# Moving the low-part subtractions of the down-projection weights from GpSimd to the Vector engine

A Trainium2 kernel in raw Bass, reviewed for correctness before it was run.

## The reference

~~~python
import math
import jax
import jax.numpy as jnp
from jax import lax
import numpy as np
D_MODEL = 1024
BATCH = 1
SEQ = 1024
DEPTH = 1
DEC_BATCH = 8
DEC_SEQ = 4
PAST_LEN = 4096
PAGE_SIZE = 128
LRU_WIDTH = 768
LRU_BLOCKS = 12
LRU_BLOCK = LRU_WIDTH // LRU_BLOCKS
CONV_W = 4
RG_C = 8.0
SSM_WIDTH = 512
SSM_GROUP = 16
SSM_GROUPS = SSM_WIDTH // SSM_GROUP
SSM_STATE = 64
ATTN_HEADS = 12
HEAD_DIM = 64
ATTN_WIDTH = ATTN_HEADS * HEAD_DIM
DILATED_GROUPS = ((128, 1), (512, 4), (2048, 16))
W_MAX = max(w for w, _ in DILATED_GROUPS)
Q_BLOCK = 128
N_BRANCH = 3
D_FF = 4 * D_MODEL
IN_COLS = LRU_WIDTH + SSM_WIDTH + 3 * ATTN_WIDTH + N_BRANCH * D_MODEL
SPLITS = (LRU_WIDTH, LRU_WIDTH + SSM_WIDTH, LRU_WIDTH + SSM_WIDTH + ATTN_WIDTH,
          LRU_WIDTH + SSM_WIDTH + 2 * ATTN_WIDTH, LRU_WIDTH + SSM_WIDTH + 3 * ATTN_WIDTH)
RMS_EPS = 1e-6
NEG_INF = -1e30
kernel_name = 'hybrid_rglru_s5_dilated_attn_decode_step'
def rms_norm(x, g):
    xf = x.astype(jnp.float32)
    y = xf * lax.rsqrt(jnp.mean(xf * xf, axis=-1, keepdims=True) + RMS_EPS)
    return (y * g.astype(jnp.float32)).astype(x.dtype)
def _linear_combine(e1, e2):
    a1, b1 = e1
    a2, b2 = e2
    return a1 * a2, a2 * b1 + b2
def _complex_combine(e1, e2):
    ar1, ai1, br1, bi1 = e1
    ar2, ai2, br2, bi2 = e2
    return (ar1 * ar2 - ai1 * ai2, ar1 * ai2 + ai1 * ar2,
            ar2 * br1 - ai2 * bi1 + br2, ar2 * bi1 + ai2 * br1 + bi2)
def rglru_branch(xa, conv_state, h0, conv_w, conv_b, wr, br, wi, bi, lam):
    B, T, _ = xa.shape
    xe = jnp.concatenate([conv_state.astype(xa.dtype), xa], axis=1)
    xc = conv_b.astype(jnp.float32) + sum(conv_w[i].astype(jnp.float32) * xe[:, i:i + T].astype(jnp.float32)
                                          for i in range(CONV_W))
    new_conv = xe[:, T:]
    xb = xc.reshape(B, T, LRU_BLOCKS, LRU_BLOCK)
    r = jax.nn.sigmoid(jnp.einsum('btnc,ncd->btnd', xb, wr.astype(jnp.float32)) + br).reshape(B, T, LRU_WIDTH)
    i_g = jax.nn.sigmoid(jnp.einsum('btnc,ncd->btnd', xb, wi.astype(jnp.float32)) + bi).reshape(B, T, LRU_WIDTH)
    log_a = -RG_C * jax.nn.softplus(-lam.astype(jnp.float32)) * r
    a = jnp.exp(log_a)
    mult = jnp.sqrt(jnp.maximum(-jnp.expm1(2.0 * log_a), 0.0))
    b = mult * (i_g * xc)
    b = b.at[:, 0].add(a[:, 0] * h0.astype(jnp.float32))
    _, h = lax.associative_scan(_linear_combine, (a, b), axis=1)
    return h.astype(xa.dtype), new_conv, h[:, -1]
def s5_branch(u, s0_re, s0_im, lam_re, lam_im, log_dt, b_re, b_im, c_re, c_im, d_skip, glu_w, glu_b):
    B, T, _ = u.shape
    ug = u.astype(jnp.float32).reshape(B, T, SSM_GROUPS, SSM_GROUP)
    lr = lam_re.astype(jnp.float32)
    li = lam_im.astype(jnp.float32)
    dt = jnp.exp(log_dt.astype(jnp.float32))[:, None]
    mag = jnp.exp(lr * dt)
    ang = li * dt
    ab_re = mag * jnp.cos(ang)
    ab_im = mag * jnp.sin(ang)
    den = lr * lr + li * li
    f_re = ((ab_re - 1.0) * lr + ab_im * li) / den
    f_im = (ab_im * lr - (ab_re - 1.0) * li) / den
    br_ = b_re.astype(jnp.float32)
    bi_ = b_im.astype(jnp.float32)
    bb_re = f_re[..., None] * br_ - f_im[..., None] * bi_
    bb_im = f_re[..., None] * bi_ + f_im[..., None] * br_
    bu_re = jnp.einsum('btgc,gnc->btgn', ug, bb_re)
    bu_im = jnp.einsum('btgc,gnc->btgn', ug, bb_im)
    s0r = s0_re.astype(jnp.float32)
    s0i = s0_im.astype(jnp.float32)
    bu_re = bu_re.at[:, 0].add(ab_re * s0r - ab_im * s0i)
    bu_im = bu_im.at[:, 0].add(ab_re * s0i + ab_im * s0r)
    a_re = jnp.broadcast_to(ab_re, (1, T) + ab_re.shape)
    a_im = jnp.broadcast_to(ab_im, (1, T) + ab_im.shape)
    _, _, s_re, s_im = lax.associative_scan(_complex_combine, (a_re, a_im, bu_re, bu_im), axis=1)
    y = (jnp.einsum('btgn,gcn->btgc', s_re, c_re.astype(jnp.float32))
         - jnp.einsum('btgn,gcn->btgc', s_im, c_im.astype(jnp.float32))
         + d_skip.astype(jnp.float32) * ug)
    z = jax.nn.gelu(y.reshape(B, T, SSM_WIDTH))
    gl = z @ glu_w.astype(jnp.float32) + glu_b.astype(jnp.float32)
    out = gl[..., :SSM_WIDTH] * jax.nn.sigmoid(gl[..., SSM_WIDTH:])
    return out.astype(u.dtype), s_re[:, -1], s_im[:, -1]
def _from_sub(a, T):
    B, d, nb, qb = a.shape[:4]
    rest = a.shape[4:]
    a = a.reshape((B, d, nb * qb) + rest)
    a = jnp.moveaxis(a, 1, 2)
    return a.reshape((B, nb * qb * d) + rest)[:, :T]
def dilated_window_attention(q, k_new, v_new, k_past, v_past):
    B, T, H, Dh = q.shape
    P = k_past.shape[1]
    front = jnp.zeros((B, W_MAX - P, H, Dh), q.dtype)
    k_all = jnp.concatenate([front, k_past.astype(q.dtype), k_new], axis=1)
    v_all = jnp.concatenate([front, v_past.astype(q.dtype), v_new], axis=1)
    scale = HEAD_DIM ** -0.5
    outs, maxes, dens = [], [], []
    for w, d in DILATED_GROUPS:
        n_back = w // d
        n_q = -(-T // d)
        qb = min(Q_BLOCK, n_q)
        n_blk = -(-n_q // qb)
        n_q_pad = n_blk * qb
        t_pad = n_q_pad * d - T
        qg = jnp.pad(q, ((0, 0), (0, t_pad), (0, 0), (0, 0))).reshape(B, n_q_pad, d, H, Dh)
        qg = jnp.moveaxis(qg, 2, 1).reshape(B, d, n_blk, qb, H, Dh)
        def to_sub(a):
            a = jnp.pad(a[:, W_MAX - w:], ((0, 0), (0, t_pad), (0, 0), (0, 0)))
            a = a.reshape(B, n_back + n_q_pad, d, H, Dh)
            return jnp.moveaxis(a, 2, 1)
        idx = jnp.arange(n_blk)[:, None] * qb + jnp.arange(qb + n_back)[None, :]
        kb = to_sub(k_all)[:, :, idx]
        vb = to_sub(v_all)[:, :, idx]
        s = jnp.einsum('brnqhc,brnkhc->brnhqk', qg, kb, preferred_element_type=jnp.float32) * scale
        qq = jnp.arange(qb)[:, None]
        kk = jnp.arange(qb + n_back)[None, :]
        band = (kk >= qq) & (kk <= qq + n_back)
        res = jnp.arange(d)[:, None, None]
        key_ok = idx[None] * d + res >= w - min(w, P)
        mask = band[None, None, None] & key_ok[:, :, None, None, :]
        s = jnp.where(mask[None], s, NEG_INF)
        m = jnp.max(s, axis=-1, keepdims=True)
        p = jnp.exp(s - m)
        den = jnp.sum(p, axis=-1)
        den_t = jnp.moveaxis(den, -1, -2)
        o = jnp.einsum('brnhqk,brnkhc->brnqhc', p, vb.astype(jnp.float32)) / den_t[..., None]
        outs.append(_from_sub(o, T))
        maxes.append(_from_sub(jnp.moveaxis(m[..., 0], -1, -2), T))
        dens.append(_from_sub(den_t, T))
    m_all = jnp.stack(maxes, axis=0)
    m_top = jnp.max(m_all, axis=0, keepdims=True)
    alpha = jnp.stack(dens, axis=0) * jnp.exp(m_all - m_top)
    o_all = jnp.stack(outs, axis=0)
    out = jnp.sum(alpha[..., None] * o_all, axis=0) / jnp.sum(alpha, axis=0)[..., None]
    return out.astype(q.dtype)
def decoder_layer(x, conv_state, lru_state, ssm_re, ssm_im, k_past, v_past, lp):
    B, T, _ = x.shape
    h = rms_norm(x, lp['norm_pre_mix'])
    proj = h @ lp['w_in']
    xa, u, q, k, v, gates = jnp.split(proj, SPLITS, axis=-1)
    q = q.reshape(B, T, ATTN_HEADS, HEAD_DIM)
    k = k.reshape(B, T, ATTN_HEADS, HEAD_DIM)
    v = v.reshape(B, T, ATTN_HEADS, HEAD_DIM)
    ya, new_conv, new_lru = rglru_branch(xa, conv_state, lru_state, lp['conv_w'], lp['conv_b'],
                                         lp['lru_wr'], lp['lru_br'], lp['lru_wi'], lp['lru_bi'], lp['lru_lambda'])
    yb, new_re, new_im = s5_branch(u, ssm_re, ssm_im, lp['ssm_lambda_re'], lp['ssm_lambda_im'], lp['ssm_log_dt'],
                                   lp['ssm_b_re'], lp['ssm_b_im'], lp['ssm_c_re'], lp['ssm_c_im'], lp['ssm_d'],
                                   lp['glu_w'], lp['glu_b'])
    yc = dilated_window_attention(q, k, v, k_past, v_past).reshape(B, T, ATTN_WIDTH)
    g = jax.nn.sigmoid(gates.astype(jnp.float32)).reshape(B, T, N_BRANCH, D_MODEL)
    merged = (g[:, :, 0] * (ya @ lp['w_proj_a']).astype(jnp.float32)
              + g[:, :, 1] * (yb @ lp['w_proj_b']).astype(jnp.float32)
              + g[:, :, 2] * (yc @ lp['w_proj_c']).astype(jnp.float32))
    x = x + rms_norm(merged.astype(x.dtype) @ lp['w_out'], lp['norm_post_mix'])
    h2 = rms_norm(x, lp['norm_pre_mlp'])
    ff = jnp.square(jax.nn.relu(h2 @ lp['mlp_w1'])) @ lp['mlp_w2']
    x = x + rms_norm(ff, lp['norm_post_mlp'])
    return x, new_conv, new_lru, new_re, new_im, k, v
def setup_inputs(seed: int = 0) -> dict:
    key = jax.random.key(seed)
    ks = jax.random.split(key, 40)
    f32 = jnp.float32
    def nrm(k, shape, scale):
        return jax.random.normal(k, shape, f32) * scale
    w_buf = min(W_MAX, PAST_LEN)
    u_lru = jax.random.uniform(ks[20], (DEPTH, LRU_WIDTH), f32, 0.9, 0.999)
    p_lru = u_lru ** (1.0 / RG_C)
    lru_lambda = jnp.log(p_lru) - jnp.log1p(-p_lru)
    lam_im_base = math.pi * jnp.arange(SSM_STATE, dtype=f32)
    return {
        'x_prompt': nrm(ks[0], (BATCH, SEQ, D_MODEL), 1.0),
        'x_sample': nrm(ks[1], (DEC_BATCH, DEC_SEQ, D_MODEL), 1.0),
        'state_conv': nrm(ks[2], (DEPTH, DEC_BATCH, CONV_W - 1, LRU_WIDTH), 1.0),
        'state_lru': nrm(ks[3], (DEPTH, DEC_BATCH, LRU_WIDTH), 0.5),
        'state_ssm_re': nrm(ks[4], (DEPTH, DEC_BATCH, SSM_GROUPS, SSM_STATE), 0.1),
        'state_ssm_im': nrm(ks[5], (DEPTH, DEC_BATCH, SSM_GROUPS, SSM_STATE), 0.1),
        'cache_k': nrm(ks[6], (DEPTH, DEC_BATCH, w_buf, ATTN_HEADS, HEAD_DIM), 1.0),
        'cache_v': nrm(ks[7], (DEPTH, DEC_BATCH, w_buf, ATTN_HEADS, HEAD_DIM), 1.0),
        'norm_pre_mix': 1.0 + nrm(ks[8], (DEPTH, D_MODEL), 0.02),
        'norm_post_mix': 1.0 + nrm(ks[9], (DEPTH, D_MODEL), 0.02),
        'norm_pre_mlp': 1.0 + nrm(ks[10], (DEPTH, D_MODEL), 0.02),
        'norm_post_mlp': 1.0 + nrm(ks[11], (DEPTH, D_MODEL), 0.02),
        'w_in': nrm(ks[12], (DEPTH, D_MODEL, IN_COLS), D_MODEL ** -0.5),
        'conv_w': nrm(ks[13], (DEPTH, CONV_W, LRU_WIDTH), CONV_W ** -0.5),
        'conv_b': nrm(ks[14], (DEPTH, LRU_WIDTH), 0.01),
        'lru_wr': nrm(ks[15], (DEPTH, LRU_BLOCKS, LRU_BLOCK, LRU_BLOCK), LRU_BLOCK ** -0.5),
        'lru_br': nrm(ks[16], (DEPTH, LRU_BLOCKS, LRU_BLOCK), 0.01),
        'lru_wi': nrm(ks[17], (DEPTH, LRU_BLOCKS, LRU_BLOCK, LRU_BLOCK), LRU_BLOCK ** -0.5),
        'lru_bi': nrm(ks[18], (DEPTH, LRU_BLOCKS, LRU_BLOCK), 0.01),
        'lru_lambda': lru_lambda,
        'ssm_lambda_re': -0.5 + nrm(ks[21], (DEPTH, SSM_GROUPS, SSM_STATE), 0.01),
        'ssm_lambda_im': lam_im_base + nrm(ks[22], (DEPTH, SSM_GROUPS, SSM_STATE), 0.01),
        'ssm_log_dt': jax.random.uniform(ks[23], (DEPTH, SSM_GROUPS), f32, math.log(0.001), math.log(0.1)),
        'ssm_b_re': nrm(ks[24], (DEPTH, SSM_GROUPS, SSM_STATE, SSM_GROUP), (2 * SSM_GROUP) ** -0.5),
        'ssm_b_im': nrm(ks[25], (DEPTH, SSM_GROUPS, SSM_STATE, SSM_GROUP), (2 * SSM_GROUP) ** -0.5),
        'ssm_c_re': nrm(ks[26], (DEPTH, SSM_GROUPS, SSM_GROUP, SSM_STATE), (2 * SSM_STATE) ** -0.5),
        'ssm_c_im': nrm(ks[27], (DEPTH, SSM_GROUPS, SSM_GROUP, SSM_STATE), (2 * SSM_STATE) ** -0.5),
        'ssm_d': nrm(ks[28], (DEPTH, SSM_GROUPS, SSM_GROUP), 1.0),
        'glu_w': nrm(ks[29], (DEPTH, SSM_WIDTH, 2 * SSM_WIDTH), SSM_WIDTH ** -0.5),
        'glu_b': nrm(ks[30], (DEPTH, 2 * SSM_WIDTH), 0.01),
        'w_proj_a': nrm(ks[31], (DEPTH, LRU_WIDTH, D_MODEL), LRU_WIDTH ** -0.5),
        'w_proj_b': nrm(ks[32], (DEPTH, SSM_WIDTH, D_MODEL), SSM_WIDTH ** -0.5),
        'w_proj_c': nrm(ks[33], (DEPTH, ATTN_WIDTH, D_MODEL), ATTN_WIDTH ** -0.5),
        'w_out': nrm(ks[34], (DEPTH, D_MODEL, D_MODEL), D_MODEL ** -0.5),
        'mlp_w1': nrm(ks[35], (DEPTH, D_MODEL, D_FF), D_MODEL ** -0.5),
        'mlp_w2': nrm(ks[36], (DEPTH, D_FF, D_MODEL), D_FF ** -0.5),
    }
def reference(x_prompt, x_sample, state_conv, state_lru, state_ssm_re, state_ssm_im, cache_k, cache_v,
              norm_pre_mix, norm_post_mix, norm_pre_mlp, norm_post_mlp, w_in, conv_w, conv_b,
              lru_wr, lru_br, lru_wi, lru_bi, lru_lambda, ssm_lambda_re, ssm_lambda_im, ssm_log_dt,
              ssm_b_re, ssm_b_im, ssm_c_re, ssm_c_im, ssm_d, glu_w, glu_b,
              w_proj_a, w_proj_b, w_proj_c, w_out, mlp_w1, mlp_w2):
    Bp, Tp, _ = x_prompt.shape
    keep = min(W_MAX, Tp)
    xp = x_prompt
    xs = x_sample
    p_conv, p_lru, p_re, p_im, p_k, p_v = [], [], [], [], [], []
    s_conv, s_lru, s_re, s_im, s_k, s_v = [], [], [], [], [], []
    for l in range(DEPTH):
        lp = {
            'norm_pre_mix': norm_pre_mix[l], 'norm_post_mix': norm_post_mix[l],
            'norm_pre_mlp': norm_pre_mlp[l], 'norm_post_mlp': norm_post_mlp[l],
            'w_in': w_in[l], 'conv_w': conv_w[l], 'conv_b': conv_b[l],
            'lru_wr': lru_wr[l], 'lru_br': lru_br[l], 'lru_wi': lru_wi[l], 'lru_bi': lru_bi[l],
            'lru_lambda': lru_lambda[l],
            'ssm_lambda_re': ssm_lambda_re[l], 'ssm_lambda_im': ssm_lambda_im[l], 'ssm_log_dt': ssm_log_dt[l],
            'ssm_b_re': ssm_b_re[l], 'ssm_b_im': ssm_b_im[l], 'ssm_c_re': ssm_c_re[l], 'ssm_c_im': ssm_c_im[l],
            'ssm_d': ssm_d[l], 'glu_w': glu_w[l], 'glu_b': glu_b[l],
            'w_proj_a': w_proj_a[l], 'w_proj_b': w_proj_b[l], 'w_proj_c': w_proj_c[l], 'w_out': w_out[l],
            'mlp_w1': mlp_w1[l], 'mlp_w2': mlp_w2[l],
        }
        zc = jnp.zeros((Bp, CONV_W - 1, LRU_WIDTH), xp.dtype)
        zl = jnp.zeros((Bp, LRU_WIDTH), jnp.float32)
        zs = jnp.zeros((Bp, SSM_GROUPS, SSM_STATE), jnp.float32)
        zk = jnp.zeros((Bp, 0, ATTN_HEADS, HEAD_DIM), xp.dtype)
        xp, c_, h_, r_, i_, k_, v_ = decoder_layer(xp, zc, zl, zs, zs, zk, zk, lp)
        p_conv.append(c_); p_lru.append(h_); p_re.append(r_); p_im.append(i_)
        p_k.append(k_[:, Tp - keep:]); p_v.append(v_[:, Tp - keep:])
        xs, c_, h_, r_, i_, k_, v_ = decoder_layer(xs, state_conv[l], state_lru[l], state_ssm_re[l],
                                                   state_ssm_im[l], cache_k[l], cache_v[l], lp)
        s_conv.append(c_); s_lru.append(h_); s_re.append(r_); s_im.append(i_)
        s_k.append(k_); s_v.append(v_)
    return (xp, xs,
            jnp.stack(p_conv), jnp.stack(p_lru), jnp.stack(p_re), jnp.stack(p_im), jnp.stack(p_k), jnp.stack(p_v),
            jnp.stack(s_conv), jnp.stack(s_lru), jnp.stack(s_re), jnp.stack(s_im), jnp.stack(s_k), jnp.stack(s_v))
_drawn_inputs = setup_inputs
def setup_inputs(seed=0):
    import zlib
    import numpy as np
    out = dict(_drawn_inputs(seed))
    spreads = {}
    factors = {'norm_pre_mix': 2.932,
     'norm_post_mix': 3.8,
     'norm_pre_mlp': 13.931,
     'norm_post_mlp': 17.749,
     'lru_br': 32.686,
     'lru_bi': 25.24,
     'ssm_lambda_re': 14.29,
     'glu_b': 8.0,
     'conv_b': 2.708,
     'ssm_c_re': 3.096,
     'ssm_c_im': 3.199}
    for name, (base, spread) in spreads.items():
        noise = np.random.default_rng([zlib.crc32(name.encode()), seed]).standard_normal(out[name].shape)
        drawn = base * np.exp(spread * noise) if base else spread * noise
        out[name] = jnp.asarray(drawn.astype(out[name].dtype))
    for name, factor in factors.items():
        out[name] = (out[name] * factor).astype(out[name].dtype)
    return out
~~~

## The kernel before

This version passed the check below.

Parts that the change does not touch are left out, as marked.

~~~python
from contextlib import ExitStack
import numpy as np
import concourse.bass as bass
from concourse import mybir
F32 = mybir.dt.float32
F32R = mybir.dt.float32r
ALU = mybir.AluOpType
ACT = mybir.ActivationFunctionType
P = 128
D = 1024
KD = D // P
T = 1024
NB, TS = 8, 4
NS = NB * TS
N = T + NS
NBLK, BLK = 3, (T + NS) // 3
LRU, S5W, AW, DFF = 768, 512, 768, 4096
HEADS, HD = 12, 64
HP = HEADS // 2
CW = 4
G, GC, NST = 32, 16, 64
J = G // 2
L = 8
C = T // L
EPS = 1e-6
W_MAX = 2048
GROUPS = ((128, 1), (512, 4), (2048, 16))
NEAR = 512
NCK = NEAR + (W_MAX - NEAR) // 16 * TS
KT = NCK // P
NK = NCK + NS
HQ = HEADS * TS
MASKED = -1e30
TINY = 2.0 ** -100
SCALE = HD ** -0.5
T_U, T_XA, T_Q, T_K, T_V = S5W // P, LRU // P, HP, HP, HP
T_GATE = 3 * KD
T_IN = T_U + T_XA + T_Q + T_K + T_V + T_GATE
K_B = S5W // P
K_A = K_C = LRU // P
FCH = 4
NCH = DFF // P // FCH
SINGLE, DOUBLE, RESIDENT = 1, 2, 0
PAIRS = ([SINGLE] * (T_IN // 2) + [DOUBLE] * 2 + [DOUBLE] * 2 + [SINGLE] * 4 + [SINGLE] * 4 + [RESIDENT] * 4
         + [SINGLE] * 2 + [SINGLE, SINGLE, DOUBLE, DOUBLE] * (NCH - 1) + [DOUBLE] * 2)
P_GLU = T_IN // 2
P_B = P_GLU + 2
P_A = P_B + 2
P_C = P_A + 4
P_OUT = P_C + 4
P_MLP = P_OUT + 4
USES = [sum(PAIRS[:i]) for i in range(len(PAIRS) + 1)]
STD = 2 * FCH
UPS = list(range(2, NCH))
SUPER = [1, 2, 3, 0]
T_NAMES = ["11", "t1", "t2", "22", "t3", "21", "t4"]
UP_ORDER = [("11", "11"), ("s1", "t1"), ("s2", "t2"), ("s3", "t3"), ("s4", "22"), ("12", "21"), ("22", "t4")]
DOWN_ORDER = [("11", "11"), ("s2", "t2"), ("s3", "t3"), ("22", "t4"), ("s1", "t1"), ("s4", "22"), ("12", "21")]
NP = len(T_NAMES)
E_DOWN = NP * len(UPS)
E_ALL = E_DOWN + 2 * NP * len(SUPER)
SPARE = E_ALL - 1
HALF, QUART = N // 2, N // 4
LAST_P, LAST_B = 4, N // 4
LAST_BANKS = 5
LAST_COLS = [(1, 0), (1, 1), (0, 0), (0, 1)]
OWN_ROWS = [1, 4, 6]
OUT_ORDER = [list(range(KD))] * 2 + [[2, 3, 0, 1, 4, 5, 6, 7]]
OUT_BANKS = 6
OWN_HIGH = KD + 4
UP_HIGH = [1, 2, 4, 5]
AFTER = [[], [], [0], [1, 2], [3], [4, 5], [6], [7]]
R_XA, R_Q, R_K, R_V = 0, T_XA, T_XA + T_Q, T_XA + T_Q + T_K
T_KEEP = T_XA + T_Q + T_K + T_V
# ... lines 75 to 77 left out
TICKS = (2, 5, 7)
NT = len(TICKS)
# ... lines 80 to 84 left out
LRU_TICK, LRU_STEP = 25 * NT + 1, 12
LRU_STEPS = {0: ["conv0"], 1: ["conv1"], 2: ["lru_load"], 3: ["gate_r"], 5: ["gate_s"], 6: ["decay0"], 7: ["decay1"],
             8: ["decay2", "root"], 9: ["gate_i"], 10: ["scan0"], 11: ["scan1", "scan2", "lru_store"]}
QUADS, ROUNDS = NB // 4, HP * NB // 4
S_TICK, S_STEP = 28 * NT, 6
S_STEPS = {0: ["scores"], 1: ["exp", "k_load"], 2: ["p_turn"], 4: ["values"], 5: ["o_turn", "v_load"]}
SIDE = {SIDE0 * NT + _n: [_step] for _n, _step in enumerate(S5_STEPS) if _step}
# ... lines 92 to 103 left out
ON_PE = ("turn", "taps", "states", "out", "gate_r", "gate_s", "gate_i", "v_turn", "scores", "p_turn", "values", "o_turn")
PE_STEPS = [_step for _n in sorted(SIDE) for _step in SIDE[_n] if _step[0] in ON_PE]
K_RING, V_RING = 8, 6
U_DMAS = P // GC + 1
TWO_PI_HI = 6.28125
TWO_PI_MID = float(np.float32(np.floor((2 * np.pi - TWO_PI_HI) * 2 ** 20) / 2 ** 20))
TWO_PI_LO = float(2 * np.pi - TWO_PI_HI - TWO_PI_MID)
ROUND = 1.5 * 2.0 ** 23
GROUPED = []
# ... lines 113 to 117 left out
NG = len(GROUPED)
FIRST = [min(_g for _g in range(NG) if any(_v == _w for _v, _q in GROUPED[_g])) for _w in range(HP)]
LAST = [max(_g for _g in range(NG) if any(_v == _w for _v, _q in GROUPED[_g])) for _w in range(HP)]
MEMBERS = [sum(len(_x) for _x in GROUPED[:_g]) for _g in range(NG + 1)]
V_GRAN, P_GRAN, GRAN = {}, {}, 0
# ... lines 123 to 172 left out
def hybrid_layer(nc, t):
    v, s, pe = nc.vector, nc.scalar, nc.tensor
    with ExitStack() as ctx:
        def sem(name):
            return ctx.enter_context(nc.semaphore(name))
        def sems(name, n):
            return [sem(f"{name}{i}") for i in range(n)]
        def own(name, shape, dt=F32):
            return ctx.enter_context(nc.sbuf_tensor(name, shape, dt))
# ... lines 182 to 193 left out
        ROW = 4 * N
        AREA = 2 * KD * ROW
# ... lines 196 to 225 left out
        QB, KH = 4096, FCH * HALF * 4
# ... lines 227 to 243 left out
        spare = (at("B", 8 * ROW, "spare_hi", [P, KD, P], F32R)[:], at("B", 8 * ROW + QB, "spare_lo", [P, KD, P], F32R)[:])
        def slot(e):
            return spare if e == SPARE else slots[e % 3]
        def sum_of(name):
            return {"s3": "21", "s4": "s1"}.get(name, name)
        def up_source(g, name):
            return q22_odd if name == "22" and g % 2 else q_b[0][sum_of(name)]
        def down_source(u, name):
            return q_b[u][{"s3": "21", "s4": "s2"}.get(name, name)]
        o_t = {"11": stage[:, 0], "22": stage[:, 1]}
# ... lines 254 to 260 left out
        RES_AT = [4 * ROW + k * ROW for k in range(4)] + [12 * ROW + 2 * QB + k * ROW for k in range(2)] + [QB + k * ROW for k in range(2)]
        res_rows = [at("B", off, f"res_y{k}", [P, N]) for k, off in enumerate(RES_AT)]
        h_d = nc.dram_tensor("tmp_h", (NP * len(SUPER), P, FCH * HALF), F32, kind="Internal").ap()
        hp_d = nc.dram_tensor("tmp_hp", (STD, P, N), F32, kind="Internal").ap()
# ... lines 265 to 269 left out
        LAST_ROWS = [1, 3, 5, 7, 0, 2, 4, 6]
        LAST_KEPT = 5 * len(UPS) + 2 * NP * len(SUPER) - 4
# ... lines 272 to 350 left out
        ps = ctx.enter_context(nc.psum_tensor("ps", [P, 8, 512], F32))
# ... lines 352 to 432 left out
        JOB = len(UPS)
        X_OPS = ["11", "22", "t1", "t2", "t3", "21", "t4"]
# ... lines 435 to 446 left out
        def _(sy):
# ... lines 448 to 687 left out
            def down_quad(n, u, name):
                c = (int(name[0]) - 1) * FCH * P + (int(name[1]) - 1) * 2 * P
                to = q_b[u][name].rearrange("p (t c k) -> p t c k", t=2, c=2)
                for a in range(2):
                    first = down_tile(2 * SUPER[n] + a) + 2 * u
# ... lines 693 to 699 left out
            T_DONE = ["22", "t3", "11", "t1", "t2", "21", "t4"]
            LATE_T = ("21", "t4")
# ... lines 702 to 713 left out
            def t_load(j):
                n = NP * SUPER[j // NP] + T_NAMES.index(DOWN_ORDER[j % NP][1])
                past(sy, t_low, j - 1)
                sy.dma_start(t_raw[j % 2][:].rearrange("p k n -> p (k n)"), h_d[n]).then_inc(t_raw_in[j % 2].sem, 16)
# ... lines 718 to 722 left out
            for g in range(len(UPS)):
                if g == 0:
                    past(sy, x_low, NP)
                else:
                    past(sy, w_low, NP * g)
                next_quad(g + 1, "22")
                if g:
                    t_store(g - 1, "21")
                    t_store(g - 1, "t4")
                past(sy, w_sum, 4 * g + 3)
                next_quad(g + 1, "11")
                past(sy, w_low, NP * g + 4)
                next_quad(g + 1, "21")
                past(sy, w_low, NP * g + 6)
                next_quad(g + 1, "12")
                for name in ("22", "t3"):
                    t_store(g, name)
                if g == JOB - 1:
                    past(sy, entry, E_DOWN - 2)
                    for n in range(2):
                        past(sy, t_out[n], 16 * (5, 2)[n] * 2)
                    t_load(0)
                    past(sy, entry, E_DOWN - 1)
                    down_quad(0, 1, "11")
                    t_load(1)
                    down_quad(0, 1, "21")
                    down_quad(0, 1, "22")
                for name in ("11", "t1", "t2"):
                    t_store(g, name)
            past(sy, entry, E_DOWN)
            down_quad(0, 1, "12")
            t_store(JOB - 1, "21")
# ... lines 755 to 771 left out
            JOBS = {1: second_job, 3: lambda: t_stores(JOB + 1)}
            job_load(0)
            for n in range(len(SUPER)):
                for i in range(NP):
# ... lines 776 to 785 left out
                    if n + 1 < len(SUPER):
                        w0, l0 = 4 * len(UPS) + 8 * n, E_DOWN + 2 * NP * n
                        for u in range(2):
                            if i == 2:
                                past(sy, w_sum, w0 + 5 + u)
                                down_quad(n + 1, u, "11")
                            if i == 3:
                                past(sy, w_low, l0 + 2 * 2 + u + 1)
                                down_quad(n + 1, u, "21")
                            if i == 5:
                                past(sy, w_low, l0 + 2 * 3 + u + 1)
                                down_quad(n + 1, u, "22")
                            if i == 6:
                                past(sy, w_low, l0 + 2 * 6 + u + 1)
                                down_quad(n + 1, u, "12")
                    elif i == NP - 1:
                        past(sy, t_low, NP * len(SUPER))
                        past(sy, w_low, E_ALL - 3)
                        for k in range(KD):
                            sy.dma_start(res_rows[k][:], t["x2_d"][:, k]).then_inc(x2_in, 16)
# ... lines 806 to 814 left out
        def _(pool):
# ... lines 816 to 821 left out
            def split(i, b, used, skip=0, to=None):
                pool.wait_ge(*used)
                pool.wait_ge(w_loaded[b], 16 * (i + 1))
                hi, lo = (w.rearrange("p k m -> p (k m)") for w in (to or (w_hi[:, b], w_lo[:, b])))
                pool.tensor_tensor(hi.rearrange("p (a m) -> p a m", a=2), w_raw[:, b].rearrange("p (a m) -> p a m", a=2), zeros[:].unsqueeze(1).broadcast_to([P, 2, KD * P // 2]), ALU.add).then_inc(w_half, 1)
                pool.wait_ge(w_half, 2 * i + (b + 1 - skip))
                pool.tensor_tensor(lo, w_raw[:, b], hi.bitcast(F32), ALU.subtract).then_inc(w_split[b], 1)
            def pair(i, before, uses, skip=0):
                for b in range(2):
# ... lines 831 to 858 left out
            for n in range(4):
                hi, lo = first_w[n]
                pool.wait_ge(o_half, KD + n + 1)
                pool.tensor_tensor(lo[:].rearrange("p k m -> p (k m)"), w_raw[:, n % 2],
                                   hi[:].rearrange("p k m -> p (k m)").bitcast(F32), ALU.subtract).then_inc(w_split[n % 2], 1)
            for i in (2, 3):
                for b in range(2):
                    split(P_MLP + i, b, (mm_ready[b], USES[P_MLP] + (1 if i == 2 else 3)), OWN_HIGH)
            def low(e, src):
                hi, lo = (w.rearrange("p k m -> p (k m)") for w in slot(e))
                past(pool, w_high, e + 1)
                pool.tensor_tensor(lo, src, hi.bitcast(F32), ALU.subtract).then_inc(w_low.sem, 1)
            def total(to, a, b, op):
                pool.tensor_tensor(to, a, b, op).then_inc(w_sum.sem, 1)
            for g in range(len(UPS)):
                q = dict(q_b[0])
                q["22"] = up_source(g, "22")
                e, n = NP * g, 4 * g
                low(e, q["11"])
                past(pool, quad_in[g % 2]["22"], 16 * (g // 2 + 1))
                past(pool, quad_in[0]["21"], 16 * (g + 1))
                past(pool, w_low, e - NP + 5)
                total(q["s1"], q["21"], q["22"], ALU.add)
                past(pool, w_sum, n + 1)
                total(q["s2"], q["s1"], q["11"], ALU.subtract)
                low(e + 1, q["s1"])
                past(pool, w_sum, n + 2)
                total(q["21"], q["11"], q["21"], ALU.subtract)
                low(e + 2, q["s2"])
                past(pool, quad_in[0]["12"], 16 * (g + 1))
                past(pool, w_low, e + 2)
                total(q["s1"], q["12"], q["s2"], ALU.subtract)
                past(pool, w_sum, n + 4)
                low(e + 3, q["21"])
                low(e + 4, q["s1"])
                low(e + 5, q["12"])
                low(e + 6, q["22"])
            def quads_in(eng, n, u, name):
                seen = 0
                if u == 0:
                    seen = 16 * (len(UPS) // 2 if name == "22" else len(UPS))
                elif name == "22":
                    seen = 16 * (len(UPS) // 2)
                past(eng, quad_in[u][name], seen + 32 * (n + 1))
            for n in range(len(SUPER)):
                e, c = E_DOWN + 2 * NP * n, 4 * len(UPS) + 8 * n
                for u in range(2):
                    q = q_b[u]
                    low(e + u, q["11"])
                    quads_in(pool, n, u, "21")
                    quads_in(pool, n, u, "22")
                    past(pool, w_low, e - 2 + u if n else 0)
                    total(q["s1"], q["21"], q["22"], ALU.add)
                    past(pool, w_sum, c + 2 * u + 1)
                    if n == 0 and u == 1:
                        past(pool, entry, E_DOWN)
                    total(q["s2"], q["s1"], q["11"], ALU.subtract)
                past(pool, w_sum, c + 4)
                for u in range(2):
                    low(e + 2 + u, q_b[u]["s2"])
                    total(q_b[u]["21"], q_b[u]["11"], q_b[u]["21"], ALU.subtract)
                past(pool, w_sum, c + 6)
                for u in range(2):
                    low(e + 4 + u, q_b[u]["21"])
                    quads_in(pool, n, u, "12")
                    past(pool, w_low, e + 2 + u + 1)
                    total(q_b[u]["s2"], q_b[u]["12"], q_b[u]["s2"], ALU.subtract)
                past(pool, w_sum, c + 8)
                for i in range(3, NP):
                    for u in range(2):
                        low(e + 2 * i + u, down_source(u, DOWN_ORDER[i][0]))
            pool.wait_ge(x2_in, 16 * KD)
            for q in range(LAST_P):
                for k in range(KD):
                    if not own_row(q, k):
                        n = rows_added(q, k)
                        pool.wait_ge(last_rows, n + 1)
                        y = res_rows[k][:, last_piece(q)]
                        pool.tensor_tensor(y, y, ff_tmp[n % 4], ALU.add).then_inc(y_done, 1)
        @block.scalar
        def _(act):
            step = Steps(act, act_own)
            def squares(n, src, ready):
                for k in range(KD):
                    ready(k)
                    wait(act, n.added, k - 1)
                    s.activation(n.t.sq[:, k % 2], src[:, k], ACT.Square).then_inc(n.sq, 1)
            def root(n):
                act.wait_ge(n.sum, 1)
                s.activation(blocks(n.t.rs[:]), pset(0), ACT.Sqrt, bias=EPS, scale=1.0 / D).then_inc(n.rs, 1)
            def high_parts(n):
                for k in range(KD):
                    act.wait_ge(n.h, k + 1)
                    s.activation(op_hi[:, k], n.t.tmp[:, k % 2], ACT.Copy).then_inc(n.hi, 1)
            def weight_high(i, b):
                act.wait_ge(w_loaded[b], 16 * (i + 1))
                s.activation(w_hi[:, b].rearrange("p k m -> p (k m)"), w_raw[:, b], ACT.Copy).then_inc(w_half, 1)
            squares(n_in, acc, lambda k: act.wait_ge(x_in[k], 16))
            for b in range(2):
                weight_high(0, b)
            root(n_in)
            high_parts(n_in)
            act.wait_ge(lam_a, 1)
            s.activation(sp[:, 1], sp[:, 0], ACT.Exp, scale=-1.0).then_inc(lam_e, 1)
            act.wait_ge(s5_par_in, 48)
            s.activation(s5_t[:, 0], s5_in[:, 2], ACT.Tanh, scale=1.0 / 16).then_inc(a5, 1)
            act.wait_ge(d5p, 1)
            s.activation(s5_t[:, 4], s5_t[:, 2], ACT.Tanh, scale=0.5).then_inc(a5, 1)
            s.activation(s5_t[:, 5], s5_t[:, 3], ACT.Sin).then_inc(a5, 1)
            s.activation(s5_t[:, 6], s5_t[:, 3], ACT.Sin, scale=0.5).then_inc(a5, 1)
# ... lines 969 to 1161 left out
            def mlp_high(q, k):
                act.wait_ge(x2_done, q * KD + k + 1)
                s.activation(mop_hi[:, k, piece(q)], res_p[:, k], ACT.Copy, scale=gains[:, 2, k:k + 1]).then_inc(n_pre.hi, 1)
            def pre_square(q, k):
                x = q * KD + k
# ... lines 1167 to 1203 left out
            def entry_high(e):
                if e == SPARE:
                    past(act, w_low, E_ALL - 2 * NP + 2 * 2 + 2)
                elif e >= 3:
                    past(act, entry, e - 2)
                if e < E_DOWN:
                    g, name = e // NP, UP_ORDER[e % NP][0]
                    src = up_source(g, name)
                    if name[0] == "s":
                        past(act, w_sum, 4 * g + {"s1": 1, "s2": 2, "s3": 3, "s4": 4}[name])
                    else:
                        past(act, quad_in[g % 2 if name == "22" else 0][name], 16 * ((g // 2 if name == "22" else g) + 1))
                else:
                    n, i, u = (e - E_DOWN) // (2 * NP), (e - E_DOWN) // 2 % NP, e % 2
                    name = DOWN_ORDER[i][0]
                    src = down_source(u, name)
                    if name[0] == "s":
                        past(act, w_sum, 4 * len(UPS) + 8 * n + {"s1": 1 + 2 * u, "s2": 2 + 2 * u, "s3": 5 + u, "s4": 7 + u}[name])
                    else:
                        seen = 16 * (len(UPS) // 2 if name == "22" else (0 if u else len(UPS)))
                        past(act, quad_in[u][name], seen + 32 * (n + 1))
                s.activation(slot(e)[0].rearrange("p k m -> p (k m)"), src, ACT.Copy).then_inc(w_high.sem, 1)
            def t_high_part(j):
                past(act, t_raw_in[j % 2], 16 * (j // 2 + 1))
                past(act, entry, E_DOWN + 2 * (j - 1) if j >= 2 else E_DOWN - NP + 2 + j)
                s.activation(down_op[j % 2][0][:].rearrange("p k n -> p (k n)"), t_raw[j % 2][:].rearrange("p k n -> p (k n)"),
                             ACT.Copy).then_inc(t_high.sem, 1)
# ... lines 1231 to 1265 left out
            past(act, x_low, NP)
            for e in range(E_ALL):
                past(act, entry, e + 1 if e < E_ALL - 2 * 2 else 0)
                if e < E_DOWN:
                    g, i = e // NP, e % NP
                    if i < 2:
                        keep(g, ("11", "22")[i], e % 2)
                if e + 3 < E_ALL:
                    entry_high(e + 3)
                if e == E_DOWN - 3:
                    t_high_part(0)
                if e == E_DOWN - 1:
                    t_high_part(1)
                if e >= E_DOWN and e % 2 and (e - E_DOWN) // 2 + 2 < NP * len(SUPER):
                    t_high_part((e - E_DOWN) // 2 + 2)
            def last_square(q, x):
                n = LAST_ROWS[x]
# ... lines 1283 to 1299 left out
        def _(dve):
# ... lines 1301 to 1318 left out
            def normed_parts(n, src, gain):
                for k in range(KD + 1):
# ... lines 1321 to 1324 left out
                    if k:
                        dve.wait_ge(n.hi, k)
                        v.tensor_tensor(op_lo[:, k - 1], n.t.tmp[:, (k - 1) % 2], op_hi[:, k - 1].bitcast(F32),
                                        ALU.subtract).then_inc(n.lo, 1)
# ... lines 1329 to 1627 left out
            for k in range(K_B):
                dve.wait_ge(op_h, k + 1)
                hi, lo = op_hi[:, k].bitcast(F32), op_lo[:, k]
                v.tensor_tensor(lo[:, 0:T].rearrange("p (k t) -> p t k", t=L), glu_src[k][:, 0:T].rearrange("p (t k) -> p t k", t=L),
                                hi[:, 0:T].rearrange("p (k t) -> p t k", t=L), ALU.subtract)
                v.tensor_tensor(lo[:, T:N].rearrange("p (b t) -> p t b", t=TS), glu_src[k][:, T:N].rearrange("p (t b) -> p t b", t=TS),
                                hi[:, T:N].rearrange("p (b t) -> p t b", t=TS), ALU.subtract).then_inc(op_l, 1)
            for n in range(K_B):
                dve.wait_ge(mm_ready[1], USES[P_GLU] + n + 1)
# ... lines 1637 to 1723 left out
            def mlp_low(q, k):
                x = q * KD + k
                dve.wait_ge(n_pre.hi, x + 1)
                v.scalar_tensor_tensor(out=mop_lo[:, k, piece(q)], in0=res_p[:, k], scalar=gains[:, 2, k:k + 1],
                                       in1=mop_hi[:, k, piece(q)].bitcast(F32), op0=ALU.mult,
# ... lines 1729 to 1793 left out
            def x_low_part(name, src):
                past(dve, x_high, X_OPS.index(name) + 1)
                hi, lo = up_op[name]
                v.tensor_tensor(flat(lo), flat(xq[src]), flat(hi).bitcast(F32), ALU.subtract).then_inc(x_low.sem, 1)
            def std_unit(n):
                scaled(n, n % 2, USES[P_MLP] + n // 2)
# ... lines 1800 to 1815 left out
            x_sum("12", "21", "11", ALU.subtract, 7)
            for n in range(5, STD):
                std_unit(n)
            for name, src in (("t3", "22"), ("21", "21"), ("t4", "12")):
                x_low_part(name, src)
            def square_of(x):
                return v.scalar_tensor_tensor(out=x, in0=x, scalar=0.0, in1=x, op0=ALU.max, op1=ALU.mult)
            def t_low_part(j):
                past(dve, t_high, j + 1)
                hi, lo = down_op[j % 2]
                v.tensor_tensor(flat(lo), flat(t_raw[j % 2]), flat(hi).bitcast(F32), ALU.subtract).then_inc(t_low.sem, 1)
            def ps_add(e, g, to, other):
                past(dve, entry, e + 1)
                past(dve, kept_act, 2 * g + 2)
                v.tensor_tensor(four(o_t[to]), four(o_t[other]), banks(e % 2), ALU.add).then_inc(kept_dve.sem, 1)
                past(dve, kept_dve, 5 * g + e % NP - 1)
            for g in range(len(UPS)):
                e, m = NP * g, NP * g
                ps_add(e + 2, g, "12", "11")
                past(dve, t_out[1], 16 * 2 * g)
                ps_add(e + 3, g, "21", "12")
                tt(o_t["12"], o_t["12"], o_t["22"], ALU.add)
                tt(o_t["22"], o_t["22"], o_t["21"], ALU.add)
                square_of(o_t["22"]).then_inc(t_made.sem, 1)
                ps_add(e + 4, g, "12", "12")
                step(square_of(o_t["12"]))
                past(dve, t_made, m + 1)
                v.tensor_tensor(o_t["t3"], o_t["22"], o_t["12"], ALU.subtract).then_inc(t_made.sem, 1)
                ps_add(e + 5, g, "11", "11")
                if g == JOB - 1:
                    t_low_part(0)
                square_of(o_t["11"]).then_inc(t_made.sem, 1)
                past(dve, t_made, m + 3)
                v.tensor_tensor(o_t["t1"], o_t["12"], o_t["11"], ALU.subtract).then_inc(t_made.sem, 1)
                v.tensor_tensor(o_t["t2"], o_t["t3"], o_t["11"], ALU.add).then_inc(t_made.sem, 1)
                ps_add(e + 6, g, "21", "21")
                square_of(o_t["21"]).then_inc(t_made.sem, 1)
                past(dve, t_made, m + 6)
                v.tensor_tensor(o_t["t4"], o_t["21"], o_t["t2"], ALU.subtract).then_inc(t_made.sem, 1)
            t_low_part(1)
            def job(c):
                past(dve, j_in, 16 * 4 * (c + 1))
                n = NP * (JOB + c)
                dve.sem_inc(t_made.sem, 1)
                v.tensor_tensor(o_t["t3"][:], o_t["22"], o_t["12"][:], ALU.subtract).then_inc(t_made.sem, 1)
                past(dve, t_made, n + 2)
                dve.sem_inc(t_made.sem, 1)
                v.tensor_tensor(o_t["t1"][:], o_t["12"][:], o_t["11"], ALU.subtract).then_inc(t_made.sem, 1)
                v.tensor_tensor(o_t["t2"][:], o_t["t3"][:], o_t["11"], ALU.add).then_inc(t_made.sem, 1)
                past(dve, t_made, n + 5)
                dve.sem_inc(t_made.sem, 1)
                v.tensor_tensor(o_t["t4"][:], o_t["21"][:], o_t["t2"][:], ALU.subtract).then_inc(t_made.sem, 1)
            def in_pieces(x, u):
                return x[:, 2 * u:2 * u + 2].rearrange("p m (z n) -> p m z n", z=2)
            def combine(to, a):
                v.tensor_tensor(flat(sums[to]), flat(sums[to]), flat(sums[a]), ALU.add).then_inc(combined.sem, 1)
            K0 = 5 * len(UPS)
            for n in range(len(SUPER)):
                last = n == len(SUPER) - 1
                for i in range(NP - 2 if last else NP):
                    j = NP * n + i
                    if n == 0 and i == 4:
                        for x in range(2):
                            past(dve, t_out[x], 16 * (5, 2)[x] * (JOB + 2))
                    for u in range(2):
                        past(dve, entry, E_DOWN + 2 * j + u + 1)
                        got, to = banks(u).rearrange("p (m z) n -> p m z n", m=2), in_pieces(sums[i], u)
                        if n == 0:
                            v.tensor_copy(to, got).then_inc(kept_dve.sem, 1)
                        else:
                            past(dve, kept_dve, K0 + 2 * (j - NP) + u + 1)
                            v.tensor_tensor(to, to, got, ALU.add).then_inc(kept_dve.sem, 1)
                    if j + 2 < NP * len(SUPER):
                        t_low_part(j + 2)
                    if n == 0 and i in (0, 2):
                        job(i // 2)
                    if last and i:
                        past(dve, kept_dve, K0 + 2 * j + 2)
                        past(dve, combined, i - 1)
                        combine(*((1, 0), (2, 1), (3, 2), (1, 4))[i - 1])
                if last:
                    combine(2, 4)
                    past(dve, combined, NP - 3)
                    combine(5, 1)
                    combine(6, 0)
            def last_sum(q, n):
                i, x = NP - 2 + q // 2, 4 * q + n
                dve.wait_ge(last_mm, x + 1)
                past(dve, combined, NP)
                to = sums[i][:, n, q % 2 * QUART:(q % 2 + 1) * QUART]
                v.tensor_tensor(to, to, ps[:, x % LAST_BANKS, 0:LAST_B], ALU.add).then_inc(last_kept, 1)
            def add_last(q, x):
                n = KD * q + x
                dve.wait_ge(n_ff.sq, n + 1)
                wait(dve, n_ff.added, n)
                if x == 0:
                    v.tensor_copy(sum_ps, ff_sq[x % 4]).then_inc(n_ff.added, 1)
                else:
                    v.tensor_tensor(sum_ps if x < KD - 1 else pre_rstd[:, last_piece(q)], sum_ps, ff_sq[x % 4], ALU.add).then_inc(n_ff.added, 1)
            def last_inverse(q):
                dve.wait_ge(n_ff.rs, q + 1)
                wait(dve, last_rows, KD * q)
                v.reciprocal(rstd_ps, ff_rs).then_inc(n_ff.h, 1)
                dve.wait_ge(n_ff.h, q + 1)
            def last_row(q, k):
                n = rows_added(q, k)
                src = last_acc(q, k)
                dve.wait_ge(last_kept, 4 * q + 4)
                if own_row(q, k):
                    to, y = own_ps, res_rows[k][:, last_piece(q)]
                    step(v.scalar_tensor_tensor(out=to, in0=src, scalar=gains[:, 3, k:k + 1], in1=rstd_ps, op0=ALU.mult, op1=ALU.mult))
                    v.tensor_tensor(y, y, to, ALU.add).then_inc(y_own, 1)
                    dve.wait_ge(y_own, OWN_ROWS.index(k) + 1)
                else:
                    wait(dve, y_done, n - 3)
                    v.scalar_tensor_tensor(out=ff_tmp[n % 4], in0=src, scalar=gains[:, 3, k:k + 1],
                                           in1=rstd_ps, op0=ALU.mult, op1=ALU.mult).then_inc(last_rows, 1)
            past(dve, w_low, E_ALL - 2)
            dve.wait_ge(x2_in, 16 * KD)
            for q in range(LAST_P):
# ... lines 1936 to 1956 left out
        def _(te):
            def product(i, b, kts, dst, w0, hi, lo, ready, uses, tick=None):
                wait(te, w_split[b], i + 1)
                wait(te, mm_free[dst], uses)
                for n, k in enumerate(kts):
                    ready(k)
                    for part, (w, x) in enumerate(((w_hi, hi), (w_hi, lo), (w_lo, hi))):
                        for q in range(NBLK):
                            mm = pe.matmul(ps[:, 3 * dst + q, 0:BLK], w[:, b, w0 + n], x[:, k, q * BLK:(q + 1) * BLK],
# ... lines 1966 to 1970 left out
            def nothing(k):
                pass
            def product_pair(tiles, kts, hi, lo, ready, uses):
                for i, b, dst, w0 in tiles:
                    wait(te, w_split[b], i + 1)
                    wait(te, mm_free[dst], uses)
                for n, k in enumerate(kts):
                    ready(k)
                    for i, b, dst, w0 in tiles:
                        for part, (w, x) in enumerate(((w_hi, hi), (w_hi, lo), (w_lo, hi))):
                            for q in range(NBLK):
                                mm = pe.matmul(ps[:, 3 * dst + q, 0:BLK], w[:, b, w0 + n], x[:, k, q * BLK:(q + 1) * BLK],
# ... lines 1983 to 2192 left out
            for m in range(KD // 2):
                for dst in range(2):
                    product(P_B + m // 2, m % 2, range(K_B, 2 * K_B), dst, K_B * dst, op_hi, op_lo,
                            lambda k: te.wait_ge(glu_l, k - K_B + 1), USES[P_B] + m)
            def projection(first, kts, hi, lo, ready):
                u0 = USES[first]
                for b in range(2):
                    product(first, b, kts, b, 0, hi, lo, ready, u0)
                with te.Fori(1, KD // 2) as i:
                    for b in range(2):
                        product(i + first, b, kts, b, 0, hi, lo, nothing, i + u0)
            projection(P_A, range(K_A), hid_hi, hid_lo, lambda k: te.wait_ge(op_l, K_B + k + 1))
            projection(P_C, range(K_C), op_hi, op_lo, lambda k: te.wait_ge(op_l, K_B + K_A + k + 1))
            def out_tile(q, pos):
# ... lines 2207 to 2210 left out
                else:
                    te.wait_ge(out_kept, x - OUT_BANKS + 1)
                    te.wait_ge(n_mix.sq, x - OUT_BANKS + 1)
                hi, lo = out_w[n]
                for k in range(KD):
                    if x == 0:
                        te.wait_ge(o_lo, k + 1)
                    elif pos == 0 and k == KD - 1:
                        te.wait_ge(o_lo, KD + q)
                    for part, (w, y) in enumerate(((hi, hid_hi), (hi, hid_lo), (lo, hid_hi))):
                        mm = pe.matmul(ps[:, x % OUT_BANKS, 0:BLK], w[:, k], y[:, k, piece(q)],
                                       start=(k == 0 and part == 0), stop=(k == KD - 1 and part == 2))
# ... lines 2223 to 2264 left out
            for b in range(2):
                te.wait_ge(w_split[b], P_MLP + 2)
                te.wait_ge(mm_free[b], USES[P_MLP] + 1)
                hi, lo = up_w[b]
                for k in range(KD):
                    for part, (w, y) in enumerate(((hi, mop_hi), (hi, mop_lo), (lo, mop_hi))):
                        for q in range(NBLK):
                            mm = pe.matmul(ps[:, 3 * b + q, 0:BLK], w[:, k], y[:, k, piece(q)],
# ... lines 2273 to 2294 left out
            def last_tile(e, op, q, n):
                (w_h, w_l), x = slot(e), 4 * q + n
                if x < LAST_BANKS:
                    past(te, kept_dve, LAST_KEPT - 1 + x // 4)
# ... lines 2299 to 2306 left out
            def strassen(e, op, bank):
                w_h, w_l = slot(e)
                for k in range(FCH):
                    for m in range(2):
# ... lines 2311 to 2315 left out
            for g in range(len(UPS)):
                for i, (_, name) in enumerate(UP_ORDER):
                    e = NP * g + i
                    past(te, w_low, e + 1)
                    if g == 0:
                        past(te, x_low, X_OPS.index(name) + 1)
# ... lines 2322 to 2328 left out
            for n in range(len(SUPER)):
                for i in range(NP):
                    j = NP * n + i
                    past(te, t_low, j + 1)
                    if n == len(SUPER) - 1 and i >= NP - 2:
                        for z in range(2):
                            q = 2 * (i - NP + 2) + z
                            for u in range(2):
                                past(te, w_low, E_DOWN + 2 * j + u + 1)
                                for m in range(2):
                                    last_tile(E_DOWN + 2 * j + u, down_op[j % 2], q, 2 * u + m)
# ... lines 2340 to 2359 left out
def kernel(**inputs):
# ... lines 2361 to 2400 left out
    sbias = np.tile(old, (HEADS, 1))
# ... lines 2402 to 2405 left out
    arrays = dict(
# ... lines 2407 to 2423 left out
        tsel=np.tile(np.eye(TS, dtype=np.float32), (HEADS, 1)),
# ... lines 2425 to 2429 left out
    for name, x in arrays.items():
        feed["in_" + name] = np.ascontiguousarray(x)
        t[name] = nc.dram_tensor("in_" + name, x.shape, F32, kind="ExternalInput").ap()
    for name, shape in outs.items():
        t[name] = nc.dram_tensor("out_" + name, shape, F32, kind="ExternalOutput").ap()
    for name, shape in scratch.items():
        t[name] = nc.dram_tensor("tmp_" + name, shape, F32, kind="Internal").ap()
# ... lines 2437 to 2458 left out
~~~

## The change

In the Strassen-style down projection, each weight entry is split into a rounded high part and a low remainder. The change takes the remainder subtraction off the Pool engine, which keeps only the quadrant sums, and gives it to the Vector engine. The Vector engine issues three entries before the loop and then one entry three places ahead after each PSUM evacuation. Explicit waits on `w_low` and `quad_in` replace the ordering that Pool's own subtractions used to give the sums.

~~~diff
--- before.py
+++ after.py
@@ -903,31 +903,25 @@
             for n in range(len(SUPER)):
                 e, c = E_DOWN + 2 * NP * n, 4 * len(UPS) + 8 * n
                 for u in range(2):
                     q = q_b[u]
-                    low(e + u, q["11"])
                     quads_in(pool, n, u, "21")
                     quads_in(pool, n, u, "22")
-                    past(pool, w_low, e - 2 + u if n else 0)
+                    quads_in(pool, n, u, "11")
+                    past(pool, w_low, e - 2 + u if n else E_DOWN)
                     total(q["s1"], q["21"], q["22"], ALU.add)
                     past(pool, w_sum, c + 2 * u + 1)
                     if n == 0 and u == 1:
                         past(pool, entry, E_DOWN)
                     total(q["s2"], q["s1"], q["11"], ALU.subtract)
                 past(pool, w_sum, c + 4)
                 for u in range(2):
-                    low(e + 2 + u, q_b[u]["s2"])
+                    past(pool, w_low, e + u + 1)
                     total(q_b[u]["21"], q_b[u]["11"], q_b[u]["21"], ALU.subtract)
-                past(pool, w_sum, c + 6)
                 for u in range(2):
-                    low(e + 4 + u, q_b[u]["21"])
                     quads_in(pool, n, u, "12")
                     past(pool, w_low, e + 2 + u + 1)
                     total(q_b[u]["s2"], q_b[u]["12"], q_b[u]["s2"], ALU.subtract)
-                past(pool, w_sum, c + 8)
-                for i in range(3, NP):
-                    for u in range(2):
-                        low(e + 2 * i + u, down_source(u, DOWN_ORDER[i][0]))
             pool.wait_ge(x2_in, 16 * KD)
             for q in range(LAST_P):
                 for k in range(KD):
                     if not own_row(q, k):
@@ -1851,9 +1845,13 @@
                 ps_add(e + 6, g, "21", "21")
                 square_of(o_t["21"]).then_inc(t_made.sem, 1)
                 past(dve, t_made, m + 6)
                 v.tensor_tensor(o_t["t4"], o_t["21"], o_t["t2"], ALU.subtract).then_inc(t_made.sem, 1)
-            t_low_part(1)
+            def low(e):
+                n, i, u = (e - E_DOWN) // (2 * NP), (e - E_DOWN) // 2 % NP, e % 2
+                hi, lo = (w.rearrange("p k m -> p (k m)") for w in slot(e))
+                past(dve, w_high, e + 1)
+                v.tensor_tensor(lo, down_source(u, DOWN_ORDER[i][0]), hi.bitcast(F32), ALU.subtract).then_inc(w_low.sem, 1)
             def job(c):
                 past(dve, j_in, 16 * 4 * (c + 1))
                 n = NP * (JOB + c)
                 dve.sem_inc(t_made.sem, 1)
@@ -1868,8 +1866,12 @@
             def in_pieces(x, u):
                 return x[:, 2 * u:2 * u + 2].rearrange("p m (z n) -> p m z n", z=2)
             def combine(to, a):
                 v.tensor_tensor(flat(sums[to]), flat(sums[to]), flat(sums[a]), ALU.add).then_inc(combined.sem, 1)
+            low(E_DOWN)
+            t_low_part(1)
+            for n in range(1, 3):
+                low(E_DOWN + n)
             K0 = 5 * len(UPS)
             for n in range(len(SUPER)):
                 last = n == len(SUPER) - 1
                 for i in range(NP - 2 if last else NP):
@@ -1884,8 +1886,10 @@
                             v.tensor_copy(to, got).then_inc(kept_dve.sem, 1)
                         else:
                             past(dve, kept_dve, K0 + 2 * (j - NP) + u + 1)
                             v.tensor_tensor(to, to, got, ALU.add).then_inc(kept_dve.sem, 1)
+                        if E_DOWN + 2 * j + u + 3 < E_ALL:
+                            low(E_DOWN + 2 * j + u + 3)
                     if j + 2 < NP * len(SUPER):
                         t_low_part(j + 2)
                     if n == 0 and i in (0, 2):
                         job(i // 2)
~~~

## The check

The check is the build for the chip, then a run in the instruction-level simulator with its race detector on. The run must end, and the outputs must be finite and agree with the reference within bounds. The ways it can end:

A. it passes
B. a data race: two accesses to the same memory (SBUF, PSUM or DRAM) that nothing orders, a PSUM bank conflict among them
C. a semaphore race: a wait that different increments can meet, or an increment or clear that is not ordered with a wait and can change what the wait sees
D. deadlock or hang: instructions wait on each other for ever, whether the build finds the cycle, the simulator stops, or the run times out
E. NaN or inf turns up in an output or on the way
F. wrong values: finite, but they differ from the reference by more than the check allows
G. a read of memory that was never written or still holds another tile's data, or an access out of bounds
H. the build refuses the kernel: no space, an operand or instruction that the hardware rules do not allow, or a check of the builder such as low-precision accumulation
I. the chip stops the program with an error

## The review, before the run

**Constants.** `NCH = 8`, so `len(UPS) = 6`. `NP = 7` gives `E_DOWN = 42`, `E_ALL = 42 + 2*7*4 = 98` and `SPARE = 97`. Every entry 0..97 must raise `w_low` once.

**Count of `w_low` (least trust).** Pool still raises it 42 times in the up phase. On the Vector engine:
- Before the loop, `low(E_DOWN)` and `for n in range(1, 3): low(E_DOWN + n)` cover 42, 43 and 44.
- In the loop, `low(E_DOWN + 2 * j + u + 3)` runs once per `(j, u)`.
- For `n` = 0..2 there are 14 calls each, 42 in all, covering 45..86.
- The last `n` runs `for i in range(NP - 2 if last else NP)`, so `i` = 0..4 and `j` = 21..25. That is 10 calls, covering 87..96.

The largest index is 42 + 50 + 1 + 3 = 96. The guard `< E_ALL` never turns false, because the loop ends before `j` = 26, which would have issued entry 97. The old Pool code ran `for i in range(3, NP)` for every `n` and did issue it. Nothing else in the change calls the new `low`, and the untouched tail cannot call a function that did not exist before. The total is 42 + 3 + 42 + 10 = 97.

The tensor engine waits `past(te, w_low, E_DOWN + 2*j + u + 1)` before each `last_tile`. At `j` = 27, `u` = 1 this asks for 98. The scalar engine does make the high part of `SPARE` at `e` = 94, but its low part never comes. The tensor engine stops inside `q` = 2 after two tiles. `last_sum` then waits on `last_mm` for ever, and Pool waits on `last_rows`. The other late waits are met: sync asks for `E_ALL - 3` = 95, Vector for 96, and the scalar engine's spare gate for 90.

**Two engines raising `w_low`.** Vector's first raise follows `ps_add(e + 6, ...)` of the last `g`. That waits `entry` 42, and entry 41 itself waited for `w_low` 42. Pool's raises are therefore all in before Vector's first. Safe.

**Slots.** `low(e)` waits `w_high` e+1. The scalar engine raises that only after `entry` e-2, so the matmuls on the same slot (e-3) are finished. Safe.

**`q["11"]`.** Pool's `s2` sum now has its own `quads_in(pool, n, u, "11")`. The reload waits `w_sum` c+5+u, and that sum now follows `past(pool, w_low, e + u + 1)`, so Vector's read precedes the reload. Safe.

**`s1` and `s2` reuse.** For `n` > 0 the wait e-2+u covers the previous `s1` (e-6+u) and `s4` (e-4+u). For `n` = 0 it waits 42. The `s4` sum waits e+2+u+1, so Vector has read `s2`. For `u` = 1 at `n` = 0, the added `"11"` wait carries the `entry` 41 order that `w_high` used to give. Safe.

**`"21"`, `"22"`, `"12"` reloads.** Sync waits on the same `w_low` numbers, which still name the same entries. Safe.

**Dropped `w_sum` c+6 and c+8 waits.** They guarded Pool's own reads of sums. Vector reads after `w_high`, and the scalar engine waited on `w_sum` first. Safe.

**Earlier cycles.** After entry x, the scalar engine makes high x+3 and Vector makes low x+3. `t_low_part(j + 2)` and the jobs come after that low and need nothing from later ones. High 46 needs `w_sum` c+5, which needs `w_low` 43, already given by `low(E_DOWN)`. No cycle before the tail.

**Operands and numerics.** The subtraction has the same operands and dtypes as Pool's and the same form as `t_low_part`. All inputs are in SBUF. Fine.

The least trusted place is the trip count of the last `n` against the look-ahead of three.

A 2%, B 2%, C 1%, D 93%, E 0%, F 1%, G 0.5%, H 0.5%, I 0%

Forecast: D

## The result

The version deadlocked.

~~~text
DeadlockException: Deadlock detected!
simulate(): machine quiescent with 17 timeline(s) still parked — deadlock:
  core 0 I-1400: parked on SemWait { wait: SyncWait { sync_type: semaphore, id: 241, ant_name: Some("y_done"), wait_mode: sem_ge_imm, wait_value: Some(9), wait_reg: None }, receive_overhead_ns: 0 }
  core 0 I-1980: parked on SemWait { wait: SyncWait { sync_type: semaphore, id: 246, ant_name: Some("last_rows"), wait_mode: sem_ge_imm, wait_value: Some(9), wait_reg: None }, receive_overhead_ns: 35 }
  core 0 I-1982: parked on DeviceAcquire { device: Engine { engine: Pool, component: WAIT_STAGE }, role: OTHER, parts: DeviceParts { mask: 65535, mode: 0 } }
  core 0 I-1984: parked on DeviceAcquire { device: Engine { engine: Pool, component: WAIT_STAGE }, role: OTHER, parts: DeviceParts { mask: 65535, mode: 0 } }
  core 0 I-1986: parked on DeviceAcquire { device: Engine { engine: Pool, component: WAIT_STAGE }, role: OTHER, parts: DeviceParts { mask: 65535, mode: 0 } }
  core 0 I-1988: parked on DeviceAcquire { device: Engine { engine: Pool, component: WAIT_STAGE }, role: OTHER, parts: DeviceParts { mask: 65535, mode: 0 } }
  core 0 I-1990: parked on DeviceAcquire { device: Engine { engine: Pool, component: WAIT_STAGE }, role: OTHER, parts: DeviceParts { mask: 65535, mode: 0 } }
  core 0 I-1992: parked on DeviceAcquire { device: Engine { engine: Pool, component: WAIT_STAGE }, role: OTHER, parts: DeviceParts { mask: 65535, mode: 0 } }
  core 0 I-1994: parked on DeviceAcquire { device: Engine { engine: Pool, component: WAIT_STAGE }, role: OTHER, parts: DeviceParts { mask: 65535, mode: 0 } }
  core 0 I-1996: parked on DeviceAcquire { device: Engine { engine: Pool, component: WAIT_STAGE }, role: OTHER, parts: DeviceParts { mask: 65535, mode: 0 } }
  core 0 I-2004: parked on DeviceAcquire { device: Engine { engine: Pool, component: ISSUE_QUEUE }, role: OTHER, parts: DeviceParts { mask: 65535, mode: 0 } }
  core 0 I-20998: parked on SemWait { wait: SyncWait { sync_type: semaphore, id: 205, ant_name: Some("sa_vt"), wait_mode: sem_ge_imm, wait_value: Some(99), wait_reg: None }, receive_overhead_ns: 12 }
  core 0 I-4072: parked on SemWait { wait: SyncWait { sync_type: semaphore, id: 145, ant_name: Some("n_ff_sum"), wait_mode: sem_ge_imm, wait_value: Some(2), wait_reg: None }, receive_overhead_ns: 4 }
  core 0 I-7268: parked on SemWait { wait: SyncWait { sync_type: semaphore, id: 146, ant_name: Some("n_ff_rs"), wait_mode: sem_ge_imm, wait_value: Some(2), wait_reg: None }, receive_overhead
~~~

## The repair

A later version passed the same check. Against the failing version:

~~~diff
--- before.py
+++ after.py
@@ -1892,18 +1892,19 @@
                     if j + 2 < NP * len(SUPER):
                         t_low_part(j + 2)
                     if n == 0 and i in (0, 2):
                         job(i // 2)
                     if last and i:
                         past(dve, kept_dve, K0 + 2 * j + 2)
                         past(dve, combined, i - 1)
                         combine(*((1, 0), (2, 1), (3, 2), (1, 4))[i - 1])
                 if last:
+                    low(E_ALL - 1)
                     combine(2, 4)
                     past(dve, combined, NP - 3)
                     combine(5, 1)
                     combine(6, 0)
             def last_sum(q, n):
                 i, x = NP - 2 + q // 2, 4 * q + n
                 dve.wait_ge(last_mm, x + 1)
                 past(dve, combined, NP)
                 to = sums[i][:, n, q % 2 * QUART:(q % 2 + 1) * QUART]
~~~

## Why

**The fault.** The change took every `low(...)` of the down phase out of Pool. That included `for i in range(3, NP):`, which for every `n`, the last one too, reached `i` = 6 and so entry 97, the `SPARE` entry. The Vector engine now issues them in two places:

- `low(E_DOWN)` and `for n in range(1, 3): low(E_DOWN + n)` cover entries 42, 43 and 44.
- `low(E_DOWN + 2 * j + u + 3)` runs once per `(j, u)` of the evacuation loop.

That loop is shorter on its last trip: `for i in range(NP - 2 if last else NP):`. With `NP` = 7 and `len(SUPER)` = 4, `j` runs from 0 to 25. That is 52 calls, covering entries 45 to 96. The guard `if E_DOWN + 2 * j + u + 3 < E_ALL:` never turns false, since its largest value is 42 + 50 + 1 + 3 = 96 and `E_ALL` is 98.

Pool's up phase gives 42 increments of `w_low` and Vector gives 55. The total is 97, where 98 entries need one each.

**How the message comes about.** The Tensor engine handles the last two `i` through `last_tile`. At `n` = 3, `i` = 6 (`j` = 27), `z` = 0, `q` = 2, it passes `u` = 0 with 97. At `u` = 1, `past(te, w_low, E_DOWN + 2 * j + u + 1)` asks for 98. This wait comes after all 97 increments in code order, and no instruction anywhere raises the 98th. There is no cycle; an increment is missing. The rest follows behind the Tensor engine:

- `n_ff_sum` ≥ 2 is a wait in lines left out. It fits the root step for `q` = 1, if the Tensor engine supplies that sum after the point where it stopped.
- `n_ff_rs` ≥ 2 is `dve.wait_ge(n_ff.rs, q + 1)` in `last_inverse` at `q` = 1.
- `last_rows` ≥ 9 is Pool's `pool.wait_ge(last_rows, n + 1)` at `n` = 8, and Pool's later instructions queue behind it.
- `y_done` ≥ 9 waits for Pool's ninth row, which Pool cannot add.

The remaining semaphore wait in the part shown, `sa_vt` ≥ 99, fits the Tensor engine's wait. That holds if `w_low` uses a semaphore of that name which already stood at 1 from an earlier use.

**The repair.** It adds one line, `low(E_ALL - 1)`, under `if last:`, after the loop over `i` and before `combine(2, 4)`. It supplies both the 98th increment and the low part of the spare entry, so it cures the fault. Lowering the Tensor engine's wait to 97 would not have cured it, because `(w_h, w_l), x = slot(e), 4 * q + n` would then take a low part that nobody computed (not run).

The new line cannot block for ever. `past(dve, w_high, e + 1)` needs the high part of entry 97. The Scalar engine issues that at `e` = 94, where `E_ALL - 2 * 2` is 94 and the `entry` wait falls to 0. Its gate asks for `w_low` 90, already reached.

The diff shows no other changed line, and the result passes. So the other moved waits, `past(pool, w_low, ...)` and the added `quads_in(pool, n, u, "11")`, had no part in the failure.

**Not settled.** The text does not tie `sa_vt` to `w_low`, and the body of `past` is left out. The tool output is cut off, so further parked instructions are unseen. The increment of `n_ff_sum` is also in lines left out.

## On a chip

It would hang a chip as well: the Tensor engine's wait asks for an increment that no instruction in the program makes. The count rests on the code; the Trainium skill, "Debugging Trainium Hangs", gives an unsatisfiable set of semaphore waits as a usual cause of kernel hangs. No chip run is shown.

## The review in hindsight

The review was right in both letter and cause. The deciding step was to list the entries that each loop covers, instead of trusting the guard `< E_ALL`. From `for i in range(NP - 2 if last else NP)` it took the last `j` as 25, found entry 96 as the largest, and added 42 + 3 + 42 + 10 = 97 against a wait for 98. It then checked that the other late waits (95, 96 and 90) were met, which left the Tensor engine's wait as the only unmet late wait on `w_low` in the code shown.

One detail of the aftermath does not fit the tool text. The review says "`last_sum` then waits on `last_mm` for ever". The parked list shows `n_ff_rs` ≥ 2, which is `last_inverse` at `q` = 1, so the Vector engine stops there and not in `last_sum`. The order of these calls lies in lines left out, so the claim was more exact than the visible code allowed. Its other consequence, Pool waiting on `last_rows`, is in the message with value 9.

## What to carry to other kernels

When work moves from one engine's loop into another's with a look-ahead, list the first and last index that each loop really issues, including trips that are cut short, and compare the total with the largest wait. A guard against running past the end says nothing about whether the end is reached. Here three entries issued before the loop made up for the look-ahead, but two missing `i` trips left the final entry with no owner. If the count is one short, issue the missing work; lowering the wait would leave its data uncomputed.
